# A change to a kernel

A Trainium2 kernel in raw Bass. Each change is traced through the code before it is run; then its result is given, and at the end why.

## The inputs

From the reference program:

~~~python
D_MODEL = 1024
BATCH = 1
SEQ = 256
DEPTH = 2
HEAD_DIM = 64
FOX_HEADS = 8
SB_HEADS = 8
DIFF_HEADS = 4
DIFF_VDIM = 2 * HEAD_DIM
FOX_WIDTH = FOX_HEADS * HEAD_DIM
SB_WIDTH = SB_HEADS * HEAD_DIM
DIFF_QK_WIDTH = DIFF_HEADS * 2 * HEAD_DIM
DIFF_V_WIDTH = DIFF_HEADS * DIFF_VDIM
BRANCH_WIDTH = 512
N_BRANCHES = 3
Q_BLOCK = 128
FFN_DIM = 3584
N_EXPERTS = 8
TOP_K = 2
RMS_EPS = 1e-6
ALIBI_MAX_BIAS = 8.0
N_DENSE = (DEPTH + 1) // 2
N_MOE = DEPTH // 2
SPLIT_SIZES = (FOX_WIDTH, FOX_WIDTH, FOX_WIDTH, FOX_HEADS,
               SB_WIDTH, SB_WIDTH, SB_WIDTH,
               DIFF_QK_WIDTH, DIFF_QK_WIDTH, DIFF_V_WIDTH,
               N_BRANCHES * D_MODEL)
IN_DIM = sum(SPLIT_SIZES)
kernel_name = 'hybrid_fox_stickbreak_diffattn_moe_block'
_drawn_inputs = setup_inputs
def setup_inputs(seed: int = 0) -> dict:
    key = jax.random.key(seed)
    ks = jax.random.split(key, 20)
    f32 = jnp.float32
    def nrm(k, shape, s):
        return jax.random.normal(k, shape, f32) * s
    return {
        'x': nrm(ks[0], (BATCH, SEQ, D_MODEL), 1.0),
        'c': nrm(ks[1], (BATCH, D_MODEL), 1.0),
        'w_ada': nrm(ks[2], (DEPTH, 2, D_MODEL, 3 * D_MODEL), D_MODEL ** -0.5),
        'b_ada': nrm(ks[3], (DEPTH, 2, 3 * D_MODEL), 0.01),
        'norm_g': 1.0 + nrm(ks[4], (DEPTH, 4, D_MODEL), 0.02),
        'w_in': nrm(ks[5], (DEPTH, D_MODEL, IN_DIM), D_MODEL ** -0.5),
        'fox_f_bias': 2.0 + nrm(ks[6], (DEPTH, FOX_HEADS), 0.5),
        'diff_lambda': nrm(ks[7], (DEPTH, 4, HEAD_DIM), 0.1),
        'diff_subln_g': 1.0 + nrm(ks[8], (DEPTH, DIFF_VDIM), 0.02),
        'w_branch': nrm(ks[9], (DEPTH, N_BRANCHES, BRANCH_WIDTH, D_MODEL), BRANCH_WIDTH ** -0.5),
        'w_out': nrm(ks[10], (DEPTH, D_MODEL, D_MODEL), D_MODEL ** -0.5),
        'ffn_w_gate': nrm(ks[11], (N_DENSE, D_MODEL, FFN_DIM), D_MODEL ** -0.5),
        'ffn_w_up': nrm(ks[12], (N_DENSE, D_MODEL, FFN_DIM), D_MODEL ** -0.5),
        'ffn_w_down': nrm(ks[13], (N_DENSE, FFN_DIM, D_MODEL), FFN_DIM ** -0.5),
        'moe_router': nrm(ks[14], (N_MOE, D_MODEL, N_EXPERTS), D_MODEL ** -0.5),
        'moe_w_gate': nrm(ks[15], (N_MOE, N_EXPERTS, D_MODEL, FFN_DIM), D_MODEL ** -0.5),
        'moe_w_up': nrm(ks[16], (N_MOE, N_EXPERTS, D_MODEL, FFN_DIM), D_MODEL ** -0.5),
        'moe_w_down': nrm(ks[17], (N_MOE, N_EXPERTS, FFN_DIM, D_MODEL), FFN_DIM ** -0.5),
    }
def setup_inputs(seed=0):
    import zlib
    import numpy as np
    out = dict(_drawn_inputs(seed))
    spreads = {}
    factors = {}
    for name, (base, spread) in spreads.items():
        noise = np.random.default_rng([zlib.crc32(name.encode()), seed]).standard_normal(out[name].shape)
        drawn = base * np.exp(spread * noise) if base else spread * noise
        out[name] = __import__('jax').numpy.asarray(drawn.astype(out[name].dtype))
    for name, factor in factors.items():
        out[name] = (out[name] * factor).astype(out[name].dtype)
    return out
~~~

## The kernel

This version passes the check below. Parts that the changes do not touch are left out, as marked.

~~~python
import math
from contextlib import ExitStack
import concourse.bass as bass
from concourse import mybir
F32 = mybir.dt.float32
F32R = mybir.dt.float32r
I32 = mybir.dt.int32
ACT = mybir.ActivationFunctionType
ALU = mybir.AluOpType
AX = mybir.AxisListType
P = 128
D = 1024
SEQ = 256
TILES = SEQ // P
KC = D // P
HEAD = 64
NE = 8
FFN = 3584
NB = 512
UC = 2
FB = FFN // NB
HALF = D // NB
FOX, SB, DIFF = range(3)
# ... lines 24 to 28 left out
SPLIT = 4
AHEAD = SPLIT - 1
ADA = 2
MIX_UNITS = 80
STEP_UNITS = 12
PASS_UNITS = STEP_UNITS * FB
MAX_OVER = 3
# ... lines 36 to 58 left out
def mixer_events():
    ev = [(0, "wff"), (3, "ff"), (4, "logf"), (4, "lam"), (5, "lam2"), (6, "consts"), (7, "cum"), (10, "cumT")]
    for n in range(3):
        e = 12 * n
        ev += [(e + 3, "evac", 3 * n), (e + 7, "evac", 3 * n + 1), (e + 11, "evac", 3 * n + 2)]
    for k, at in enumerate(SCORE_AT):
        late = HEADS[k][0] == DIFF
        ev += [(at, "scores", k), (at + 1, "exp", k), (at + 3 + late, "probsT", k), (at + 5 + late, "values", k)]
        if late:
            ev.append((at + 2, "combine", k))
    for at, what in zip((5, 6, 8, 9, 17, 18, 21, 24, 28, 29, 34, 37),
                        [(n, qk, t) for n in range(3) for qk in range(2) for t in range(2)]):
        ev.append((at, "qkT") + what)
    ev += [(31, "oT", 0, 0), (38, "oT", 0, 1), (48, "oT", 1, 0), (50, "oT", 1, 1)]
    ev += [(55, "diffnorm"), (56, "diffscale"), (60, "oT", 2, 0), (62, "oT", 2, 1)]
    for n in range(3):
        for c in range(HALF):
            ev.append((JOB_END[9 + 4 * n + 2 * c], "gates", n, c))
            ev.append((JOB_END[9 + 4 * n + 2 * c + 1], "merge", n, c))
    ev += [(69, "mergedT", 0), (73, "mergedT", 1)]
    ev += [(GATE_AT, "gate"), (SCALE_AT, "scale")]
    order = {"evac": 0, "gates": 0, "merge": 0, "values": 2, "probsT": 3, "oT": 4, "qkT": 5, "scores": 6}
    return sorted(ev, key=lambda x: (x[0], order.get(x[1], 1)))
GATE_AT, SCALE_AT = MIX_UNITS - 4, MIX_UNITS - 2
EVENTS = mixer_events()
T_USES = [e[1:] for e in EVENTS if e[1] in ("ff", "cum", "cumT", "qkT", "probsT", "oT")]
T_AT = {key: i for i, key in enumerate(T_USES)}
NT = len(T_USES)
NH = len(HEADS)
ADA_MIX = {0: [(0, 2), (1, 0), (1, 1), (1, 2)], 1: [(2, 2), (3, 0), (3, 1), (3, 2)]}
MIX_PIECES = 4 * KC
FFN_PIECES = 2 * KC
PIECE_AT = [2 + 2 * i for i in range(MIX_PIECES)]
PIECE_LEAD = AHEAD + 2
def region(s, part):
    return part if part < 2 else 2 + s % 2
def build(nc, x, c, w_ada, b_ada, norm_g, w_in, fox_f_bias, diff_lambda, diff_subln_g, w_branch,
# ... lines 96 to 98 left out
    with ctx:
        def sb(name, shape, dt=F32, into=ctx):
            return into.enter_context(nc.sbuf_tensor(name, shape, dt))
# ... lines 102 to 180 left out
        wr = sb("wr", [P, KC, NE], into=ffn_stack)
        wr_split = sb("wr_split", [P, KC, 2, NE], F32R, into=ffn_stack)
# ... lines 183 to 193 left out
        ps = ctx.enter_context(nc.psum_tensor("ps", [P, 8, NB], F32))
# ... lines 195 to 200 left out
        start_landed = [sem(f"start_landed{i}") for i in range(KC)]
        start_used, x_landed, c_landed = sem("start_used"), sem("x_landed"), sem("c_landed")
        small_landed, gpre_landed, gpost_landed = sem("small_landed"), sem("gpre_landed"), sem("gpost_landed")
        router_landed, consts_ready, mixconst_ready = sem("router_landed"), sem("consts_ready"), sem("mixconst_ready")
        mask_ready, c_ready = sem("mask_ready"), sem("c_ready")
        sums_bcast, gate_ready, shift_ready, scale_ready = (
            sem("sums_bcast"), sem("gate_ready"), sem("shift_ready"), sem("scale_ready"))
        y_squared, y_scaled, y_summed = sem("y_squared"), sem("y_scaled"), sem("y_summed")
        rstd_ready, x_ready, h_ready = sem("rstd_ready"), sem("x_ready"), sem("h_ready")
        hT_filled, hT_half, hT_ready = sem("hT_filled"), sem("hT_half"), sem("hT_ready")
# ... lines 211 to 225 left out
        wr_half, wr_ready = sem("wr_half"), sem("wr_ready")
# ... lines 227 to 242 left out
        FFN_AT = [MIX_UNITS, 2 * MIX_UNITS + PASS_UNITS]
# ... lines 244 to 299 left out
        def _(sp):
# ... lines 301 to 325 left out
            def mixer(layer):
                p = 0
                for i in range(MIX_UNITS):
                    if i == RAW:
                        if layer:
                            sp.wait_ge(y_squared, 8)
                        else:
                            sp.wait_ge(start_used, 2 * KC)
# ... lines 334 to 343 left out
                    while p < MIX_PIECES and PIECE_AT[p] + PIECE_LEAD <= i:
                        s, part = ADA_MIX[layer][p // KC]
# ... lines 346 to 350 left out
            def ffn(u0, pas, w_gate, w_up, w_down, dense):
                def wide(at, step, w, cols):
                    for k in range(4):
                        load_unit((u0 + at + k, step, pas), chunks(w)[:, UC * k:UC * (k + 1), cols])
                def down(at, step, f):
                    rows = w_down.rearrange("(f r) n -> f r n", r=NB)
                    rows = rows[f] if isinstance(f, int) else rows[bass.ds(f, 1)].rearrange("o r n -> (o r) n")
                    for k in range(4):
                        load_unit((u0 + at + k, step, pas), chunks(rows)[
                            :, UC * (k % 2):UC * (k % 2 + 1), NB * (k // 2):NB * (k // 2 + 1)])
                wide(0, 0, w_gate, slice(0, NB))
                wide(4, 0, w_up, slice(0, NB))
                if dense:
                    load_g(1)
                    for part in range(2):
                        load_bias(BIAS0[1] + part, 2, part)
                        load_piece((PIECE0[1] + part, 0), 2, part, 0)
                with sp.Fori(1, FB) as f:
                    wide(8, f - 1, w_gate, bass.ds(f * NB, NB))
                    if dense:
                        for part in range(2):
                            load_piece((PIECE0[1] + 2 + part, (f - 1) * 2), 2, part, f)
                    wide(12, f - 1, w_up, bass.ds(f * NB, NB))
                    down(16, f - 1, f - 1)
                if dense:
                    for part in range(2):
                        load_piece((PIECE0[1] + 14 + part, 0), 2, part, KC - 1)
                down(PASS_UNITS - 4, 0, FB - 1)
# ... lines 379 to 394 left out
            sp.dma_start(wr[:], chunks(moe_router[0])).then_inc(router_landed, 16)
# ... lines 396 to 400 left out
            passes = sp.value_load(expert_i[0:1, MAX_OVER:MAX_OVER + 1], min_val=NE, max_val=NE + MAX_OVER)
# ... lines 402 to 411 left out
        def _(pool):
# ... lines 413 to 424 left out
            for layer in range(2):
                if layer:
                    pool.wait_ge(y_squared, 8)
                else:
                    pool.wait_ge(start_used, 2 * KC)
# ... lines 430 to 461 left out
            own(nc.gpsimd.iota(rank[:], pattern=[[0, TILES], [-1, NE]], base=NE, channel_multiplier=0,
                               allow_small_or_imprecise_dtypes=True))
            nc.gpsimd.iota(index[:], pattern=[[1, NE]], base=0, channel_multiplier=0,
                           allow_small_or_imprecise_dtypes=True).then_inc(moeconst_ready, 1)
        @block.tensor
        def _(pe):
            mm = nc.tensor.matmul
            def unit(u, banks, stationary, c0, opens, closes):
# ... lines 470 to 476 left out
                        last = mm(bank, lo, w_hi[:, s, k], start=False, stop=closes and k == UC - 1)
# ... lines 478 to 488 stand in the diff
                    last = mm(ps[:, bank + c], ones[:], ada_sum[:, r, c * NB:(c + 1) * NB], start=True, stop=True)
                last.then_inc(sums_bcast, 1)
            def gate(s):
                pe.wait_ge(ada_used, PIECES_BY_END[s])
                if s in (0, 2):
                    pe.wait_ge(mT_ready, s + 2)
                bcast_sum(region(s, 2), 6)
                bcast_sum(0, 4)
            def scale(s):
                if s:
                    pe.wait_ge(gate_ready, s)
                bcast_sum(1, 6)
            def turn_rows(s, half):
                if half == 0:
                    pe.wait_ge(shift_ready, s + 1)
                else:
                    pe.wait_ge(scale_ready, s + 1)
                for t in range(TILES):
                    pe.wait_ge(h_ready, 4 * s + 2 * half + t + 1)
                    for k in range(4):
                        last = nc.tensor.transpose(ps[:, 4 + 2 * half + t, k * P:(k + 1) * P],
                                                   h[:, t, (4 * half + k) * P:(4 * half + k + 1) * P], ident[:])
                    last.then_inc(hT_filled, 1)
            def before_first(s, c0):
                if c0 == UC:
                    turn_rows(s, 1)
                if c0 in (0, 4):
                    pe.wait_ge(hT_ready, 2 * s + 1 + c0 // 4)
            def mixer(layer):
# ... lines 518 to 521 left out
                def event(e):
# ... lines 523 to 565 left out
                    elif what == "oT":
# ... lines 567 to 573 left out
                            last = nc.tensor.transpose(psT[:, k * P:(k + 1) * P],
                                                       o_rows[:, n % 2, t, k * P:(k + 1) * P], ident[:])
                        last.then_inc(t_filled, 1)
                    elif what == "gate":
                        gate(2 * layer)
                    elif what == "scale":
                        scale(2 * layer + 1)
                    elif what == "mergedT":
                        half = e[2]
                        pe.wait_ge(merged_ready, 6 * layer + 5 + half)
                        if half == 0:
                            pe.wait_ge(exp_done, heads0 + NH)
# ... lines 586 to 588 left out
                        for t in range(TILES):
                            for k in range(4):
                                last = nc.tensor.transpose(
                                    ps[:, 4 + 2 * half + t, k * P:(k + 1) * P],
                                    h[:, t, half * NB + k * P:half * NB + (k + 1) * P], ident[:])
                        last.then_inc(mT_filled, 1)
                def scores(k):
# ... lines 596 to 609 left out
                    for m in range(maps):
                        bank = ps[:, 4 + (m if branch == DIFF else k % 2)]
                        for b in range(TILES):
# ... lines 613 to 615 left out
                            if branch == FOX:
                                mm(o, cum_sta[:, k % 2, b * P:(b + 1) * P], cum_mov[:, 0:keys], start=True, stop=False,
                                   skip_group_check=True)
# ... lines 619 to 621 left out
                            else:
                                mm(o, slope_r[:, hd], dist_r[:, b * P:b * P + keys], start=True, stop=False,
                                   skip_group_check=True)
                            half = m if branch == DIFF else hd % 2
# ... lines 626 to 649 left out
                ev = list(EVENTS)
# ... lines 651 to 672 left out
            def ffn(u0, pas, g0, dense):
                tiles = range(TILES if dense else 1)
                gates = [ps[:, 4 + t] for t in tiles]
                ups = [ps[:, 6 + t] for t in tiles] if dense else [ps[:, 5]]
                downs = [[ps[:, 2 * c + t] for t in tiles] for c in range(HALF)] if dense else \
                    [[ps[:, c]] for c in range(HALF)]
                sta = of(hT_hi, hT_lo) if dense else of(xg_hi, xg_lo)
                act_sta = of(aT_hi, aT_lo)
                def steps(f):
                    return pas * FB + (g0 + 0) + f
                def wide(at, step, banks):
                    for k in range(4):
                        if dense and at == 0:
                            before_first(1, UC * k)
                        unit((u0 + at + k, step, pas), banks, sta, UC * k, k == 0, k == 3)
                def down(at, step, closes=False):
                    for c in range(HALF):
                        for k in range(2):
                            unit((u0 + at + 2 * c + k, step, pas), downs[c], act_sta, UC * k, False,
                                 closes and k == 1)
                        if dense and closes and c == 0:
                            gate(1)
                            scale(2)
                def turn(f):
                    pe.wait_ge(act_done, steps(f) + 1)
                    for t in tiles:
                        for k in range(4):
                            last = nc.tensor.transpose(ups[t][:, k * P:(k + 1) * P], act_s[:, t, k * P:(k + 1) * P],
# ... lines 701 to 703 left out
                if not (isinstance(pas, int) and pas == 0 and g0 == 0):
                    pe.wait_ge(aT_ready, steps(0))
                wide(4, 0, ups)
                if not dense:
# ... lines 708 to 713 left out
                if not dense:
# ... lines 715 to 726 left out
                pe.wait_ge(aT_ready, steps(FB))
                down(PASS_UNITS - 4, 0, True)
            def gather(pas):
                pe.wait_ge(rows_picked, pas + 1)
                if not isinstance(pas, int):
                    pe.wait_ge(summed, pas * 2)
                for k in range(KC):
# ... lines 734 to 737 left out
            def scatter(pas):
                pe.wait_ge(yexp_copied, pas + 1)
                pe.wait_ge(cols_ready, pas + 1)
                for t in range(TILES):
                    for c in range(HALF):
                        last = mm(ps[:, 2 + 4 * t + c], pick_cols[:, t * P:(t + 1) * P], y_exp[:, c * NB:(c + 1) * NB],
                                  start=True, stop=True)
                    last.then_inc(scattered, 1)
            pe.wait_ge(consts_ready, 1)
            pe.wait_ge(start_used, 2 * KC)
            bcast_sum(0, 4)
            scale(0)
            turn_rows(0, 0)
            mixer(0)
            turn_rows(1, 0)
            ffn(FFN_AT[0], 0, 0, True)
# ... lines 754 to 764 stand in the diff
            chosen = [route[:, 1, t] for t in range(TILES)]
            mm(ps[:, 1, 0:NE], tri_strict[:], chosen[0], start=True, stop=True)
            mm(ps[:, 1, NE:2 * NE], ones[:], chosen[0], start=True, stop=False)
            mm(ps[:, 1, NE:2 * NE], tri_strict[:], chosen[1], start=False, stop=True)
            mm(ps[:, 1, 2 * NE:3 * NE], ones[:], chosen[0], start=True, stop=False)
            mm(ps[:, 1, 2 * NE:3 * NE], ones[:], chosen[1], start=False, stop=True).then_inc(count_done, 1)
# ... lines 771 to 776 left out
            passes = pe.value_load(expert_i[0:1, MAX_OVER:MAX_OVER + 1], min_val=NE, max_val=NE + MAX_OVER)
            with pe.Fori(0, passes) as pas:
                pe.wait_ge(xg_ready, pas + 1)
                ffn(FFN_AT[1], pas, FB, False)
            pe.wait_ge(xg_ready, passes + 1)
            scatter(passes)
        @block.scalar
        def _(act):
            own = Own(act, act_own)
            go = nc.scalar.activation
            def split(u):
                const, step, pas = u
                act.wait_ge(raw_landed[raw_slot(u)[0]], landings(u))
                if not (isinstance(step, int) and isinstance(pas, int) and place(u) < SPLIT):
                    act.wait_ge(unit_used, place(u) - SPLIT + 1)
                go(w_hi[:, const % SPLIT], raw_slot(u)[1], ACT.Copy).then_inc(hi_ready, 1)
            done = [0]
            def split_to(n):
# ... lines 795 to 800 stand in the diff
                if s < 3:
                    junk = gate_s if s == 1 else staged
# ... lines 803 to 813 left out
                        act.wait_ge(y_squared, 4 * s + t + 1)
                if s < 3:
                    act.wait_ge(y_summed, s + 1)
                own(go(stat[:, 6:8], stat[:, 4:6], ACT.Ln, bias=eps_col[:, 0:1], scale=1.0 / D))
                go(stat[:, 8:10], stat[:, 6:8], ACT.Exp, scale=-0.5).then_inc(rstd_ready, 2)
            def shift(s):
                act.wait_ge(sums_bcast, 1 + 3 * s)
                go(half_rows(mod_shift), ps[:, 4:6], ACT.Copy).then_inc(shift_ready, 1)
            def norm(s):
                for t in range(TILES):
                    if s:
                        act.wait_ge(x_ready, 2 * (s - 1) + t + 1)
# ... lines 826 to 828 left out
                    own(go(stat[:, 12 + t:13 + t], stat[:, 10 + t:11 + t], ACT.Ln, bias=eps_col[:, 0:1],
                           scale=1.0 / D))
                    go(stat[:, 14 + t:15 + t], stat[:, 12 + t:13 + t], ACT.Exp, scale=-0.5).then_inc(rstd_ready, 1)
                if s == 0:
                    shift(0)
                    split_to(AHEAD)
                for half in range(2):
                    for t in range(TILES):
                        act.wait_ge(hT_filled, 4 * s + 2 * half + t + 1)
                        go(by_tile(hT_hi, 4 * half, 4)[:, t],
                           ps[:, 4 + 2 * half + t].rearrange("p (c k) -> p c k", k=P), ACT.Copy
                           ).then_inc(hT_half, 1)
            def mixer(layer):
# ... lines 842 to 845 left out
                def event(e):
                    what = e[1]
                    if what == "wff":
                        act.wait_ge(small_landed, 64 * (layer + 1))
                        go(wff_split[:, :, 0], wff[:], ACT.Copy).then_inc(wff_half, 1)
                    elif what == "consts":
                        act.wait_ge(mixconst_ready, layer + 1)
                        for b in range(4):
                            go(slope_r[:, b], ident[:], ACT.Copy, scale=2.0 ** (-2 * (b + 1)))
                        go(dist_r[:], distf[:], ACT.Copy)
                        go(mask_r[:], maskf.rearrange("p (m k) -> p m k", m=2), ACT.Copy).then_inc(mask_ready, 1)
# ... lines 857 to 864 left out
                    elif what == "cumT":
                        act.wait_ge(t_filled, uses0 + T_AT[e[1:]] + 1)
                        go(cumT[:], psT[:, 0:SEQ], ACT.Copy).then_inc(t_read, 1)
                    elif what == "evac":
# ... lines 869 to 872 left out
                        if kind == "v":
                            go(values_in[:, n % 2], src, ACT.Copy).then_inc(job_read, 1)
# ... lines 875 to 877 left out
                    elif what == "qkT":
                        _, _, n, qk, t = e
                        act.wait_ge(t_filled, uses0 + T_AT[e[1:]] + 1)
                        go(qkT[:, n % 2, qk, :, t * P:(t + 1) * P], psT.rearrange("p (c k) -> p c k", k=P),
                           ACT.Copy).then_inc(t_read, 1)
# ... lines 883 to 910 left out
                    elif what == "probsT":
                        k = e[2]
                        act.wait_ge(t_filled, uses0 + T_AT[e[1:]] + 1)
                        go(probsT[:, k % 2], psT[:, 0:3 * P], ACT.Copy).then_inc(t_read, 1)
                    elif what == "oT":
                        _, _, n, t = e
                        act.wait_ge(t_filled, uses0 + T_AT[e[1:]] + 1)
                        go(by_tile(oT_hi, 0, 4)[:, t], psT.rearrange("p (c k) -> p c k", k=P), ACT.Copy
                           ).then_inc(t_half, 1)
                    elif what == "diffscale":
                        act.wait_ge(dsum_ready, layer + 1)
                        own(go(dstat[:, 1], dstat[:, 0], ACT.Ln, bias=eps_col[:, 0:1], scale=1.0 / P))
                        go(dstat[:, 1], dstat[:, 1], ACT.Exp, scale=-0.5).then_inc(drstd_ready, 1)
                    elif what == "gates":
                        _, _, n, col = e
                        j = 9 + 4 * n + 2 * col
                        job_wait(j)
                        if n or col:
                            act.wait_ge(merged_ready, 6 * layer + 2 * n + col)
                        go(staged[:], ps[:, pair(j):pair(j) + 2], ACT.Sigmoid).then_inc(job_read, 1)
                    elif what == "gate":
                        shift(2 * layer + 1)
                    elif what == "mergedT":
                        half = e[2]
                        act.wait_ge(mT_filled, 2 * layer + half + 1)
                        dst = by_tile(hT_hi, 4 * half, 4)
                        for t in range(TILES):
                            last = go(dst[:, t], ps[:, 4 + 2 * half + t].rearrange("p (c k) -> p c k", k=P), ACT.Copy)
                        last.then_inc(mT_half, 1)
                limit = base + MIX_UNITS + (AHEAD if layer == 0 else 0)
                for e in EVENTS:
                    split_to(min(base + e[0] + 1 + AHEAD, limit))
                    event(e)
                split_to(limit)
            def ffn(u0, pas, g0, dense):
                n = TILES if dense else 1
                gates = ps[:, 4:4 + n]
                ups = ps[:, 6:8] if dense else ps[:, 5:6]
                def steps(f):
                    return pas * FB + g0 + f
                def silu(f, at, step):
                    act.wait_ge(unit_used, place((u0 + at, step, pas)))
                    if not (isinstance(f, int) and dense):
                        act.wait_ge(act_done, steps(f))
                    go(gate_s[:, 0:n], gates, ACT.Silu).then_inc(silu_done, 1)
                def turned(f):
                    act.wait_ge(aT_filled, steps(f) + 1)
                    for t in range(n):
                        last = go(by_tile(aT_hi, 0, 4)[:, t], ups[:, t].rearrange("p (c k) -> p c k", k=P), ACT.Copy)
                    last.then_inc(aT_half, 1)
                def splits(at, step, k):
# ... lines 962 to 968 stand in the diff
                silu(0, 4, 0)
                splits(7, 0, 4)
                if not dense:
                    act.wait_ge(cols_filled, pas + 1)
                    go(pick_cols[:], ps[:, 0, 0:SEQ], ACT.Copy).then_inc(cols_ready, 1)
                turned(0)
                with act.Fori(1, FB) as f:
                    splits(11, f - 1, 4)
                    silu(f, 12, f - 1)
                    splits(15, f - 1, 8)
                    turned(f)
                splits(PASS_UNITS - 1, 0, 1)
                if not dense:
                    act.wait_ge(gathered, pas + 2)
                    go(by_chunk(xg_hi), ps[:, 6:8], ACT.Copy).then_inc(xg_half, 1)
# ... lines 984 to 986 left out
            go(ident_r[:], ident[:], ACT.Copy).then_inc(idr_ready, 1)
# ... lines 988 to 992 left out
            norm(1)
            ffn(FFN_AT[0], 0, 0, True)
            done[0] = FFN_AT[0] + PASS_UNITS
            use_exp_ln()
            shift(2)
            split_to(MIX_AT[1] + 2)
            close(1)
            norm(2)
            mixer(1)
            use_exp_ln()
            close(2)
# ... lines 1004 to 1019 stand in the diff
            go(half_rows(y_exp), ps[:, 0:2], ACT.Copy).then_inc(yexp_copied, 1)
            act.wait_ge(summed, passes * 2 + 2)
            close(3)
        @block.vector
        def _(dve):
            own = Own(dve, dve_own)
            tt, ts, stt = nc.vector.tensor_tensor, nc.vector.tensor_scalar, nc.vector.scalar_tensor_tensor
            copy = nc.vector.tensor_copy
            reduce = nc.vector.tensor_reduce
            def split(u):
                dve.wait_ge(hi_ready, place(u) + 1)
                tt(w_lo[:, u[0] % SPLIT], raw_slot(u)[1], w_hi[:, u[0] % SPLIT].bitcast(F32), ALU.subtract
                   ).then_inc(lo_ready, 1)
            done = [0]
            def split_to(n):
                while done[0] < n:
                    split((done[0], 0, 0))
                    done[0] += 1
            def piece(p, s, part, c0, bias=None):
                dve.wait_ge(ada_landed[p[0] % ADA], p[1] * (16 // ADA) + 16 * (p[0] // ADA + 1))
                if not (isinstance(p[1], int) and p[0] == 0):
                    dve.wait_ge(ada_used, p[1] + p[0])
                total = ada_sum[:, region(s, part)]
# ... lines 1043 to 1045 left out
                col = c_silu[:, c0:c0 + 1] if isinstance(c0, int) else c_cur[:, 0:1]
# ... lines 1047 to 1051 left out
            def gate(s, bank=6):
                dve.wait_ge(sums_bcast, 3 + 3 * s)
                dve.wait_ge(gpost_landed, 16 * (s + 1))
                tt(half_rows(mod_gate), ps[:, bank:bank + 2], half_rows(g_post), ALU.mult).then_inc(gate_ready, 1)
            def scale(s):
                dve.wait_ge(sums_bcast, 2 + 3 * s)
                dve.wait_ge(gpre_landed, 16 * (s + 1))
                stt(half_rows(mod_scale), ps[:, 6:8], 1.0, half_rows(g_pre), ALU.add, ALU.mult).then_inc(scale_ready, 1)
            def close(s):
                dve.wait_ge(gate_ready, s + 1)
                if s < 3:
                    for i in range(HALF):
                        dve.wait_ge(unit_used, y_units(s, i))
                        for t in (1, 0):
                            if t == 0:
                                dve.wait_ge(y_squared, 4 * s + 2 * i + 1)
                            y, cols = y_block(s, i, t)
                            tt(h[:, t, cols], y, mod_gate[:, cols], ALU.mult).then_inc(y_scaled, 1)
                    dve.wait_ge(y_squared, 4 * s + 4)
                    tt(stat[:, 4:6], stat[:, 0:2], stat[:, 2:4], ALU.add).then_inc(y_summed, 1)
                    dve.wait_ge(y_scaled, 4 * s + 4)
                else:
                    for t in range(TILES):
                        own(tt(h[:, t], y_acc[:, t], mod_gate[:], ALU.mult))
                dve.wait_ge(rstd_ready, 4 + 4 * s)
                for t in range(TILES):
                    stt(xs[:, t], h[:, t], stat[:, 8 + t:9 + t], xs[:, t], ALU.mult, ALU.add).then_inc(x_ready, 1)
            def norm(s):
# ... lines 1080 to 1082 left out
                def modulate(half, t):
                    cols = slice(half * NB, (half + 1) * NB)
                    if half == 0:
# ... lines 1086 to 1088 left out
                    if half == 0 and t == 0:
                        dve.wait_ge(shift_ready, s + 1)
                    tt(h[:, t, cols], h[:, t, cols], mod_shift[:, cols], ALU.add).then_inc(h_ready, 1)
                def low(half, t):
                    dve.wait_ge(hT_half, 4 * s + 2 * half + t + 1)
                    return tt(by_tile(hT_lo, 4 * half, 4)[:, t],
                              ps[:, 4 + 2 * half + t].rearrange("p (c k) -> p c k", k=P),
                              by_tile(hT_hi, 4 * half, 4)[:, t].bitcast(F32), ALU.subtract)
                modulate(0, 0)
                modulate(0, 1)
                modulate(1, 0)
                low(0, 0)
                low(0, 1).then_inc(hT_ready, 1)
                if s == 0:
                    split_to(2)
                modulate(1, 1)
                low(1, 0)
                low(1, 1).then_inc(hT_ready, 1)
            def mixer(layer):
                heads0, uses0 = NH * layer, NT * layer
                base = MIX_AT[layer]
                def event(e):
                    what = e[1]
                    if what == "wff":
                        dve.wait_ge(wff_half, layer + 1)
                        tt(wff_split[:, :, 1], wff[:], wff_split[:, :, 0].bitcast(F32), ALU.subtract
                           ).then_inc(wff_ready, 1)
                    elif what == "ff":
                        dve.wait_ge(t_filled, uses0 + T_AT[e[1:]] + 1)
                        pre = psT[:, 0:32].rearrange("p (t a n) -> p a t n", t=TILES, a=2)
                        own(tt(fgate[:, 0], pre[:, 0], f_bias[:].unsqueeze(1).to_broadcast([P, TILES, 8]), ALU.add))
                        tt(fgate[:, 0], fgate[:, 0], pre[:, 1], ALU.add).then_inc(fpre_ready, 1)
                        dve.wait_ge(fpre_ready, layer + 1)
                        dve.sem_inc(t_read, 1)
                    elif what == "lam":
# ... lines 1124 to 1128 left out
                        stt(fgate[:, 3], fgate[:, 0], 0.0, fgate[:, 2], ALU.min, ALU.subtract).then_inc(logf_ready, 1)
# ... lines 1130 to 1141 left out
                    elif what == "scores":
                        k = e[2]
                        branch = HEADS[k][0]
                        if branch == SB:
# ... lines 1146 to 1153 left out
                            tt(soft[:, k % 2], z, tail[:], ALU.subtract).then_inc(loga_ready, 1)
# ... lines 1155 to 1199 left out
                    elif what == "diffscale":
                        dve.wait_ge(drstd_ready, layer + 1)
                        o = o_rows[:, 0].rearrange("p t (n k) -> p (t n) k", k=P)
                        own(tt(o, o, dstat[:, 1].unsqueeze(2).to_broadcast([P, 8, P]), ALU.mult))
                        tt(o, o, subln[:].unsqueeze(1).to_broadcast([P, 8, P]), ALU.mult).then_inc(dscaled, 1)
                    elif what == "oT":
                        _, _, n, t = e
                        dve.wait_ge(t_half, 6 * layer + 2 * n + t + 1)
                        tt(by_tile(oT_lo, 0, 4)[:, t], psT.rearrange("p (c k) -> p c k", k=P),
                           by_tile(oT_hi, 0, 4)[:, t].bitcast(F32), ALU.subtract).then_inc(t_read, 1)
                    elif what == "merge":
# ... lines 1211 to 1216 left out
                        if n == 0:
                            tt(dst, br, staged[:], ALU.mult).then_inc(merged_ready, 1)
                        else:
                            own(tt(staged[:], br, staged[:], ALU.mult))
                            tt(dst, dst, staged[:], ALU.add).then_inc(merged_ready, 1)
                    elif what == "gate":
                        gate(2 * layer)
                    elif what == "scale":
                        scale(2 * layer + 1)
                    elif what == "mergedT":
                        half = e[2]
                        dve.wait_ge(mT_half, 2 * layer + half + 1)
                        for t in range(TILES):
                            last = tt(by_tile(hT_lo, 4 * half, 4)[:, t],
                                      ps[:, 4 + 2 * half + t].rearrange("p (c k) -> p c k", k=P),
                                      by_tile(hT_hi, 4 * half, 4)[:, t].bitcast(F32), ALU.subtract)
                        last.then_inc(mT_ready, 1)
                limit = base + MIX_UNITS + (AHEAD if layer == 0 else 0)
                p = 0
                for i in range(MIX_UNITS):
                    split_to(min(base + i + 1 + AHEAD, limit))
# ... lines 1238 to 1240 left out
                    while p < MIX_PIECES and PIECE_AT[p] <= i:
                        s, part = ADA_MIX[layer][p // KC]
                        piece((PIECE0[2 * layer] + p, 0), s, part, p % KC,
                              BIAS0[2 * layer] + p // KC if p % KC == 0 else None)
                        p += 1
            def ffn(u0, pas, g0, dense):
                n = TILES if dense else 1
                ups = ps[:, 6:8] if dense else ps[:, 5:6]
                def steps(f):
                    return pas * FB + g0 + f
                def splits(at, step, k):
                    for i in range(k):
                        split((u0 + at + i, step, pas))
                def product(f, at, step):
                    dve.wait_ge(silu_done, steps(f) + 1)
                    dve.wait_ge(unit_used, place((u0 + at, step, pas)))
                    tt(act_s[:, 0:n], gate_s[:, 0:n], ups, ALU.mult).then_inc(act_done, 1)
                def turned(f):
                    dve.wait_ge(aT_half, steps(f) + 1)
                    for t in range(n):
# ... lines 1261 to 1267 stand in the diff
                    for part in range(2):
                        piece((PIECE0[1] + part, 0), 2, part, 0, BIAS0[1] + part)
                splits(7, 0, 4)
                product(0, 8, 0)
                if not dense:
                    gather_sum(pas)
                turned(0)
                if not dense:
                    pick(pas + 1)
                with dve.Fori(1, FB) as f:
                    splits(11, f - 1, 4)
                    if dense:
                        copy(c_cur[:], c_silu[:, bass.ds(f, 1)]).then_inc(ccur_ready, 1)
                        dve.wait_ge(ccur_ready, f)
                        for part in range(2):
                            piece((PIECE0[1] + 2 + part, (f - 1) * 2), 2, part, f)
                    splits(15, f - 1, 4)
                    product(f, 16, f - 1)
                    splits(19, f - 1, 4)
                    turned(f)
                splits(PASS_UNITS - 1, 0, 1)
                if dense:
                    for part in range(2):
                        piece((PIECE0[1] + 14 + part, 0), 2, part, KC - 1)
# ... lines 1292 to 1294 left out
            def gathered_low():
                tt(by_chunk(xg_lo), ps[:, 6:8], by_chunk(xg_hi).bitcast(F32), ALU.subtract).then_inc(xg_ready, 1)
            def gather_sum(pas):
                at = table[:, bass.ds(pas, 1)] if not isinstance(pas, int) else table[:, pas:pas + 1]
                copy(cur_w[:], at.rearrange("p o q t -> p (o q) t")[:, 2]).then_inc(curw_ready, 1)
                dve.wait_ge(curw_ready, pas + 1)
                for t in range(TILES):
                    dve.wait_ge(scattered, pas * 2 + t + 1)
                    dst = half_rows(y_acc[:, t])
# ... lines 1304 to 1310 stand in the diff
                for t in range(TILES):
                    last = ts(pick_rows[:, t], slots[:], cur[:, 0, t:t + 1], cur[:, 1, t:t + 1], ALU.is_equal, ALU.mult)
                last.then_inc(rows_picked, 1)
            def routing():
                bc = lambda col: col.unsqueeze(2).to_broadcast([P, TILES, NE])
                both = ps[:, 0, 0:4 * NE].rearrange("p (t a e) -> p a t e", t=TILES, a=2)
                own(copy(rt[:, 0], both[:, 0]))
                own(tt(rt[:, 0], rt[:, 0], both[:, 1], ALU.add))
                for a in range(2):
                    logits, equal, first, hot = rt[:, 5 * a], rt[:, 5 * a + 1], rt[:, 5 * a + 2], rt[:, 5 * a + 3]
                    own(reduce(rs[:, 2 * a], logits, AX.X, ALU.max))
                    own(tt(equal, logits, bc(rs[:, 2 * a]), ALU.is_equal))
                    own(tt(first, equal, rank[:], ALU.mult))
                    own(reduce(rs[:, 2 * a + 1], first, AX.X, ALU.max))
                    own(tt(hot, first, bc(rs[:, 2 * a + 1]), ALU.is_equal))
                    if a == 0:
                        own(stt(rt[:, 5], hot, FAR, logits, ALU.mult, ALU.add))
                tt(rs[:, 4], rs[:, 2], rs[:, 0], ALU.subtract).then_inc(wdiff_ready, 1)
                tt(route[:, 1], rt[:, 3], rt[:, 8], ALU.add).then_inc(sel_ready, 1)
# ... lines 1330 to 1332 left out
                own(tt(rs[:, 8], rs[:, 5], rs[:, 7], ALU.mult))
                tt(rt[:, 4], rt[:, 3], bc(rs[:, 7]), ALU.mult)
                own(tt(rt[:, 9], rt[:, 8], bc(rs[:, 8]), ALU.mult))
                tt(route[:, 2], rt[:, 4], rt[:, 9], ALU.add)
                dve.wait_ge(count_done, 1)
                copy(route[:, 0], ps[:, 1, 0:2 * NE].rearrange("p (t e) -> p t e", t=TILES))
# ... lines 1339 to 1360 left out
            for k in range(KC):
                dve.wait_ge(start_landed[k], 16)
                for part in range(2):
                    if k:
                        dve.wait_ge(start_used, 2 * (k - 1) + part + 1)
                    else:
                        dve.wait_ge(bias_landed, 16 * (part + 1))
                    stt(ada_sum[:, part], ada_start[:, k, part], c_silu[:, k:k + 1],
                        ada_sum[:, part] if k else ada_bias[:], ALU.mult, ALU.add).then_inc(start_used, 1)
                    if k == 0:
                        dve.wait_ge(start_used, part + 1)
                        dve.sem_inc(bias_used, 1)
            scale(0)
            norm(0)
            mixer(0)
            close(0)
            norm(1)
            ffn(FFN_AT[0], 0, 0, True)
            done[0] = FFN_AT[0] + PASS_UNITS
            gate(1)
            scale(2)
            split_to(MIX_AT[1] + 2)
            close(1)
            norm(2)
            mixer(1)
            close(2)
# ... lines 1387 to 1392 stand in the diff
            pick(0)
            second_passes()
            dve.wait_ge(xg_half, 1)
# ... lines 1396 to 1402 stand in the diff
            close(3)
_INS = ["x", "c", "w_ada", "b_ada", "norm_g", "w_in", "fox_f_bias", "diff_lambda", "diff_subln_g", "w_branch",
        "w_out", "ffn_w_gate", "ffn_w_up", "ffn_w_down", "moe_router", "moe_w_gate", "moe_w_up", "moe_w_down"]
_OUTS = [((1, SEQ, D), "float32")]
def kernel(**inputs):
# ... lines 1408 to 1413 left out
    for name in _INS:
        a = _np.ascontiguousarray(inputs[name])
        arrays[f"in_{name}_dram"] = a
        args.append(nc.dram_tensor(f"in_{name}_dram", a.shape, _mybir.dt.from_np(a.dtype), kind="ExternalInput").ap())
    for i, (shape, dtype) in enumerate(_OUTS):
        dt = _mybir.dt.from_np(_np.dtype(dtype))
        args.append(nc.dram_tensor(f"out_{i}_dram", shape, dt, kind="ExternalOutput").ap())
# ... lines 1421 to 1423 left out
~~~

## The check

Each version is built for the chip and then run in the instruction-level simulator with its race detector on. The run must end, and the outputs must be finite and agree with the reference within bounds. A version can fail by a data race, a semaphore race, a deadlock, NaN or inf, wrong values, a read of memory that it has not written, or a refusal by the build. The simulator fills memory that was never written with NaN and refuses most reads of bytes that still belong to an earlier tile. The race detector takes semaphore waits and drains, with what follows from them, as order. Queue order serves between TensorE's matmuls and transposes, except in the row-tile case below; on another engine it does not order a compute instruction's write after an earlier compute instruction's read, whatever the distance. It also counts as data races, when nothing orders them, two engines on one PSUM bank and 32-partition quadrant, reads included; two matmuls from different row tiles of one tiling mode into one bank and quadrant; and two Pool instructions in which different Q7 cores both read or both write the same 16 partitions, the cores being counted from each operand's start partition. A wait on an engine's compute instruction covers its earlier compute instructions. Most reads of SBUF or PSUM bytes last written under another tensor's name are refused, padding included.

## Change 1, to the kernel above

~~~diff
--- before.py
+++ after.py
@@ -478,11 +478,11 @@
                 return last.then_inc(unit_used, 1)
             def of(hi, lo):
                 return lambda t, c: (hi[:, c, t * P:(t + 1) * P], lo[:, c, t * P:(t + 1) * P])
-            def narrow(o, t, w):
-                for k in range(KC):
+            def narrow(o, t, w, chunks_=range(KC)):
+                for k in chunks_:
                     for part, x in enumerate(of(hT_hi, hT_lo)(t, k)):
                         last = mm(o, x, w[:, k].rearrange("p a n -> p (a n)"), start=k == 0 and part == 0,
-                                  stop=k == KC - 1 and part == 1)
+                                  stop=k == KC - 1 and part == 1, skip_group_check=True)
                 return last
             def bcast_sum(r, bank):
                 for c in range(HALF):
@@ -754,11 +754,13 @@
             turn_rows(2, 0)
             mixer(1)
             turn_rows(3, 0)
-            turn_rows(3, 1)
-            pe.wait_ge(hT_ready, 8)
             pe.wait_ge(wr_ready, 1)
-            for t in range(TILES):
-                last = narrow(ps[:, 0, 2 * t * NE:2 * (t + 1) * NE], t, wr_split)
+            for half in range(2):
+                if half:
+                    turn_rows(3, 1)
+                pe.wait_ge(hT_ready, 7 + half)
+                for t in range(TILES):
+                    last = narrow(ps[:, 0, 2 * t * NE:2 * (t + 1) * NE], t, wr_split, range(4 * half, 4 * half + 4))
             last.then_inc(router_done, 1)
             bcast_sum(region(3, 2), 2)
             pe.wait_ge(sel_ready, 1)
@@ -795,6 +797,8 @@
                 while done[0] < n:
                     split((done[0], 0, 0))
                     done[0] += 1
+            def use_silu():
+                nc.scalar.preload_act_table_set("silu_and_others")
             def use_exp_ln():
                 nc.scalar.preload_act_table_set("natural_log_exp_and_others")
             def close(s):
@@ -962,7 +966,8 @@
                     for i in range(k):
                         split((u0 + at + i, step, pas))
                 if not dense:
-                    splits(0, 0, AHEAD)
+                    if not isinstance(pas, int):
+                        splits(0, 0, AHEAD)
                     act.wait_ge(unit_used, place((u0, 0, pas)))
                     go(half_rows(y_exp), ps[:, 0:2], ACT.Copy).then_inc(yexp_copied, 1)
                 splits(3, 0, 4)
@@ -1004,16 +1009,20 @@
             norm(3)
             act.wait_ge(router_landed, 16)
             go(wr_split[:, :, 0], wr[:], ACT.Copy).then_inc(wr_half, 1)
+            for k in range(AHEAD):
+                split((FFN_AT[1] + k, 0, 0))
             act.wait_ge(wdiff_ready, 1)
             go(rs[:, 5], rs[:, 4], ACT.Exp).then_inc(wexp_ready, 1)
+            use_silu()
             act.wait_ge(moeconst_ready, 1)
             go(pick_cols[:], zero_r[:, 0:SEQ].bitcast(F32), ACT.Copy).then_inc(cols_ready, 1)
             act.wait_ge(gathered, 1)
             go(by_chunk(xg_hi), ps[:, 6:8], ACT.Copy).then_inc(xg_half, 1)
             act.wait_ge(yexp_zero, 1)
+            ffn(FFN_AT[1], 0, FB, False)
             act.wait_ge(passes_ready, 1)
             passes = act.value_load(expert_i[0:1, MAX_OVER:MAX_OVER + 1], min_val=NE, max_val=NE + MAX_OVER)
-            with act.Fori(0, passes) as pas:
+            with act.Fori(1, passes) as pas:
                 ffn(FFN_AT[1], pas, FB, False)
             use_exp_ln()
             act.wait_ge(unit_used, passes * PASS_UNITS + FFN_AT[1])
@@ -1261,7 +1270,7 @@
                         last = tt(by_tile(aT_lo, 0, 4)[:, t], ups[:, t].rearrange("p (c k) -> p c k", k=P),
                                   by_tile(aT_hi, 0, 4)[:, t].bitcast(F32), ALU.subtract)
                     last.then_inc(aT_ready, 1)
-                if not dense:
+                if not dense and not isinstance(pas, int):
                     splits(0, 0, AHEAD)
                 splits(3, 0, 4)
                 if dense:
@@ -1304,7 +1313,7 @@
                     stt(dst, ps[:, 2 + 4 * t:4 + 4 * t], cur_w[:, t:t + 1], dst, ALU.mult, ALU.add).then_inc(summed, 1)
             def pick(pas):
                 at = table[:, bass.ds(pas + 1, 1)] if not isinstance(pas, int) else table[:, pas + 1:pas + 2]
-                if not isinstance(pas, int):
+                if not (isinstance(pas, int) and pas == 0):
                     dve.wait_ge(cols_filled, pas)
                 copy(cur[:], at.rearrange("p o q t -> p (o q) t")).then_inc(cur_ready, 1)
                 dve.wait_ge(cur_ready, pas + 1)
@@ -1387,6 +1396,8 @@
             norm(3)
             dve.wait_ge(wr_half, 1)
             tt(wr_split[:, :, 1], wr[:], wr_split[:, :, 0].bitcast(F32), ALU.subtract).then_inc(wr_ready, 1)
+            for k in range(AHEAD):
+                split((FFN_AT[1] + k, 0, 0))
             dve.wait_ge(moeconst_ready, 1)
             dve.wait_ge(router_done, 1)
             routing()
@@ -1396,7 +1407,8 @@
             gathered_low()
             gate(3, 2)
             passes = dve.value_load(expert_i[0:1, MAX_OVER:MAX_OVER + 1], min_val=NE, max_val=NE + MAX_OVER)
-            with dve.Fori(0, passes) as pas:
+            ffn(FFN_AT[1], 0, FB, False)
+            with dve.Fori(1, passes) as pas:
                 ffn(FFN_AT[1], pas, FB, False)
             gather_sum(passes)
             dve.wait_ge(summed, passes * 2 + 2)
~~~

### Trace

1. The hunks in order.
- H1: `narrow` takes `chunks_` and passes `skip_group_check=True`.
- H2: on PE, router matmuls into `ps[:, 0]` are split into two halves. `turn_rows(3, 1)` moves into the second half, after `pe.wait_ge(wr_ready, 1)`.
- H3: adds `use_silu`.
- H4: ACT `ffn` skips `splits(0, 0, AHEAD)` for an int `pas`.
- H5: ACT splits units `FFN_AT[1]+k` after `wr_half`, then runs `ffn(..., 0, ...)` ahead of `passes_ready`, with `Fori(1, passes)`.
- H6: DVE `ffn` skips the same splits for an int `pas`.
- H7: `pick` waits on `cols_filled` for every `pas` but int 0.
- H8: DVE splits three units after `wr_ready`.
- H9: DVE peels pass 0.

2. H1, PSUM bits. With half 0, t = 0, the outputs are columns 0:16 of bank 0, chunks 0..3, with start=True at k=0, part 0. With t = 1 they are columns 16:32 of the same bank, again start=True at k=0. Does the second start disturb the first group? The Trainium skill's PSUM page says a first matmul clears the written bits of the whole 2 KiB bank on every quadrant it writes. So t = 0's bits are cleared while its group is still open. In half 1, t = 0 resumes at k=4 with start=False, finds clear bits and overwrites. Chunks 0..3 of tile 0's logits would be lost. `skip_group_check=True` only silences a check. That is a value fault, provided PE gets that far.

3. H2, wait order on PE. The new order is: `turn_rows(3, 0)`; `wait_ge(wr_ready, 1)`; `wait_ge(hT_ready, 7)`; narrow for chunks 0..3; `turn_rows(3, 1)`; `wait_ge(hT_ready, 8)`; narrow for chunks 4..7. Who raises `wr_ready`? DVE does: `norm(3)`, then `dve.wait_ge(wr_half, 1)`, then `tt(wr_split[:, :, 1], ...).then_inc(wr_ready, 1)`. Does `norm(3)` finish on DVE without the second half of the transposes? Values for s = 3:
- `turn_rows(3, 0)` raises `hT_filled` twice, from 12 to 14.
- ACT `norm(3)`, half 0, waits for 13 and 14, and raises `hT_half` to 14.
- ACT half 1, t = 0 waits `hT_filled >= 4*3 + 2*1 + 0 + 1 = 15`.
- DVE `norm(3)`: `low(0, 0)` and `low(0, 1)` wait `hT_half` 13 and 14, and raise `hT_ready` to 7. `modulate(1, 1)` follows, then `low(1, 0)` waits `hT_half >= 15`.

4. Can `hT_filled` reach 15? Its increments come from `turn_rows`. The only call for s = 3, half 1 is the one in the new loop, behind `wait_ge(wr_ready, 1)`. `before_first` calls `turn_rows(s, 1)`, but for s = 3 no printed code calls it, since the expert `ffn` guards that call with `dense`. So 15 requires PE to pass the `wr_ready` wait.

5. Could `wr_ready` be raised without that? On ACT, `go(wr_split[:, :, 0], wr[:], ACT.Copy).then_inc(wr_half, 1)` stands after `norm(3)` and after `act.wait_ge(router_landed, 16)`. ACT is itself stopped inside `norm(3)` at 15, so `wr_half` stays 0. DVE is stopped in `low(1, 0)`, ahead of its own `wr_ready` line. The context lines of the diff show both placements, and neither moved. The cycle is:
- PE waits on `wr_ready`, from DVE after `norm(3)`;
- DVE waits on `hT_half` 15, from ACT;
- ACT waits on `hT_filled` 15, from PE behind its wait.

Before the change `turn_rows(3, 1)` preceded `wr_ready`, which kept this chain open-ended. Nothing in it depends on timing.

6. Could an earlier fault stop the run first? The PE half-0 narrow into bank 0 sits behind the wait, so step 2's loss is never executed. H1's default argument leaves the earlier `narrow` use with `range(KC)`, so its order and start flags are as before. The added flag changes no arithmetic there.

7. H5 and H8, early splits. Units 244, 245 and 246 (2*80 + 84 = 244) need `unit_used` at least 241, 242 and 243, and mixer(1) takes it to 244. They also need raw loads. Whether SP issues those ahead of its `value_load` is in the lines left out (396 to 400). This is left undecided, but both splits stand after `norm(3)`, so they cannot be reached before the stall.

8. H4, H6 and H9, the peeled pass. Each engine splits 244..246 once outside and skips them inside for int `pas`, and `Fori(1, passes)` goes on with splits for register `pas`. Per-pass counts match PE's unchanged `Fori(0, passes)`. ACT's first `silu` waits `act_done >= steps(0) = 7`, which the dense ffn's seven products supply.

9. H7. `pick(1)` is now called with an int, and waits `cols_filled >= 1`, then `cur_ready >= 2`; `table[:, 2:3]` is the same column that register `pas` = 0 gave. The condition keeps the wait that the register form had. Nothing is wrong here.

10. H3. `use_silu` preloads a table set by name. The Trainium skill does not say whether a set of that name exists. The same mechanism is used for the exp/ln set, and Silu is already used in the kernel. A build refusal is a small residual possibility.

11. Weighing. The wait cycle of steps 3 to 5 is certain on every schedule and is met before the lost partial sum of step 2, which lies behind it. The forecast is that the run stops with PE on `wr_ready`, ACT on `hT_filled` 15 and DVE on `hT_half` 15. A secondary chance is wrong values, should some unseen line break the cycle.

Verdict before the run: it deadlocks (chance of passing: 2 in 100).

### Result

The version deadlocked.

~~~text
DeadlockException: Deadlock detected!
simulate(): machine quiescent with 14 timeline(s) still parked — deadlock:
  Core 0: ACT waits for PE, PE waits for DVE, DVE waits for ACT.
  The program has branches, so an instruction said to be still to come may never run.
  Core 0: ACT is stuck at I-6857 (Activation, kernel.py:842): hT_filled (Sem149) is 14 and must be >= 15. PE I-5221 (Matmult, kernel.py:509) would add 1, but comes 21 instructions after I-5199, where PE is stuck; 1 more instruction would add to it.
  Core 0:
~~~

## Trying a fix

Steps 3 to 5 found this cycle: ACT needs `hT_filled` 15 and has 14; PE's `wr_ready` wait precedes that increment. Preparing `wr_split` between `norm(3)`'s halves keeps the early router work. Step 2 found the hidden second fault; only tile 0 may start bank 0.

~~~diff
--- before.py
+++ after.py
@@ -479,8 +479,8 @@
             def of(hi, lo):
                 return lambda t, c: (hi[:, c, t * P:(t + 1) * P], lo[:, c, t * P:(t + 1) * P])
-            def narrow(o, t, w, chunks_=range(KC)):
+            def narrow(o, t, w, chunks_=range(KC), opens=True):
                 for k in chunks_:
                     for part, x in enumerate(of(hT_hi, hT_lo)(t, k)):
-                        last = mm(o, x, w[:, k].rearrange("p a n -> p (a n)"), start=k == 0 and part == 0,
+                        last = mm(o, x, w[:, k].rearrange("p a n -> p (a n)"), start=opens and k == 0 and part == 0,
                                   stop=k == KC - 1 and part == 1, skip_group_check=True)
                 return last
@@ -761,5 +761,6 @@
                 pe.wait_ge(hT_ready, 7 + half)
                 for t in range(TILES):
-                    last = narrow(ps[:, 0, 2 * t * NE:2 * (t + 1) * NE], t, wr_split, range(4 * half, 4 * half + 4))
+                    last = narrow(ps[:, 0, 2 * t * NE:2 * (t + 1) * NE], t, wr_split, range(4 * half, 4 * half + 4),
+                                  t == 0)
             last.then_inc(router_done, 1)
             bcast_sum(region(3, 2), 2)
@@ -843,4 +844,7 @@
                            ps[:, 4 + 2 * half + t].rearrange("p (c k) -> p c k", k=P), ACT.Copy
                            ).then_inc(hT_half, 1)
+                    if s == 3 and half == 0:
+                        act.wait_ge(router_landed, 16)
+                        go(wr_split[:, :, 0], wr[:], ACT.Copy).then_inc(wr_half, 1)
             def mixer(layer):
                 heads0, uses0 = NH * layer, NT * layer
@@ -1008,6 +1012,4 @@
             close(2)
             norm(3)
-            act.wait_ge(router_landed, 16)
-            go(wr_split[:, :, 0], wr[:], ACT.Copy).then_inc(wr_half, 1)
             for k in range(AHEAD):
                 split((FFN_AT[1] + k, 0, 0))
@@ -1111,4 +1113,7 @@
                 if s == 0:
                     split_to(2)
+                if s == 3:
+                    dve.wait_ge(wr_half, 1)
+                    tt(wr_split[:, :, 1], wr[:], wr_split[:, :, 0].bitcast(F32), ALU.subtract).then_inc(wr_ready, 1)
                 modulate(1, 1)
                 low(1, 0)
@@ -1395,6 +1400,4 @@
             close(2)
             norm(3)
-            dve.wait_ge(wr_half, 1)
-            tt(wr_split[:, :, 1], wr[:], wr_split[:, :, 0].bitcast(F32), ALU.subtract).then_inc(wr_ready, 1)
             for k in range(AHEAD):
                 split((FFN_AT[1] + k, 0, 0))
~~~

`wr_ready` now needs only first-half work, so PE can reach `turn_rows(3, 1)`. Tile 0's start clears bank 0, tile 1 overwrites its clear columns, and second-half matmuls add to both. The risks are the left-out wait before SP's `wr` load, which likely needs only work before `norm(3)`, and the early splits of units 244 to 246, whose loads likely precede SP's `value_load`. These risks leave a pass likelier than not. Chance of passing: 77 in 100.

The patched version passed the check.

The pass bears out both repairs together: the run ends and the values agree. Neither was tested alone, and the patched version was not run on a chip. It cures both faults and keeps the split router work. It adds order: `norm(3)`'s second half now stands behind the `router_landed` wait on ACT and, but for `modulate(1, 0)`, behind the `wr_half` wait on DVE. "`wr_ready` now needs only first-half work" is false: `modulate(1, 0)` precedes it on DVE, but needs no second-half transpose. The forecast guessed at SP's left-out wait and loads.

## Why change 1 failed

One rule decides the failure, and a second the fault that lay behind it. Each engine runs its own stream and a wait stops it until the count is reached; before the change the second-half transposes stood ahead of the router wait. By the PSUM page of the Trainium skill, a start clears the written bits of its whole bank in the quadrants it writes; each tile's group used to finish before the next started. A chip would hang too (not run).

The trace in hindsight. The forecast was right. Steps 3 to 5 decided it. Recounted: 2*80 + 84 = 244, the split waits 241 to 243, and `steps(0)` = 7 all hold. Step 10's doubt is settled as far as the build goes, since the program reached the simulator. Step 6's remark on the earlier `narrow` use rests on left-out lines. Step 7 left the raw loads open; the patched version keeps the early splits and ends, so those loads do arrive, and no cycle runs through the early splits. Step 2's second fault was never run with the cycle gone, so no run shows its wrong values.

To carry over. When work that feeds other engines is moved behind a semaphore wait, follow that semaphore's producers back through their engines' program order and check that none stands after a wait on the moved work. When an accumulation is split in two, check also that no other group starts in the same PSUM bank and quadrant in between.
